# A change to a kernel

A Trainium2 kernel in raw Bass for eight cores. Each change is traced through the code before it is run; then its result is given, and at the end why.

## The reference

~~~python
import jax, jax.numpy as jnp
from jax import lax
import numpy as np
D_MODEL = 2048
BATCH = 16
SEQ = 2048
DEPTH = 2
WIDTH_POOL = D_MODEL // 4
WIDTH_CONV = (3 * D_MODEL) // 8
WIDTH_SGU = D_MODEL - WIDTH_POOL - WIDTH_CONV
POOL_WINDOWS = (2, 4, 8, 16)
N_POOL_GROUPS = len(POOL_WINDOWS)
POOL_GROUP_DIM = WIDTH_POOL // N_POOL_GROUPS
CONV_WIDTH = 31
N_SGU_HEADS = 6
SGU_HEAD_DIM = WIDTH_SGU // N_SGU_HEADS
CHUNK = 128
D_FF = 4 * D_MODEL
IN_WIDTH = WIDTH_POOL + 2 * WIDTH_CONV + 2 * WIDTH_SGU
N_MOD = 6
LN_EPS = 1e-5
ALPHA = (2.0 * DEPTH) ** 0.25
BETA = (8.0 * DEPTH) ** -0.25
MOD_INIT = 0.5
kernel_name = 'hybrid_pool_conv_sgu_deepnorm_block'
def _layer_norm(x, g, b):
    xf = x.astype(jnp.float32)
    mu = jnp.mean(xf, axis=-1, keepdims=True)
    var = jnp.mean(jnp.square(xf - mu), axis=-1, keepdims=True)
    y = (xf - mu) * lax.rsqrt(var + LN_EPS)
    return (y * g.astype(jnp.float32) + b.astype(jnp.float32)).astype(x.dtype)
def _causal_mean_minus_self(a, window):
    S = a.shape[1]
    af = a.astype(jnp.float32)
    cs = jnp.cumsum(af, axis=1)
    lagged = jnp.pad(cs, ((0, 0), (window, 0), (0, 0)))[:, :S]
    count = jnp.minimum(jnp.arange(1, S + 1, dtype=jnp.float32), float(window))
    mean = (cs - lagged) / count[None, :, None]
    return (mean - af).astype(a.dtype)
def _pool_mixer(a, w_grp, ls):
    B, S, _ = a.shape
    a = a.reshape(B, S, N_POOL_GROUPS, POOL_GROUP_DIM)
    pooled = jnp.stack([_causal_mean_minus_self(a[:, :, g], w) for g, w in enumerate(POOL_WINDOWS)], axis=2)
    y = jnp.einsum('bsgc,gcd->bsgd', pooled, w_grp)
    return y.reshape(B, S, WIDTH_POOL) * ls
def _conv_module(val, gate, conv_w, conv_b, ln_g, ln_b):
    h = val * jax.nn.sigmoid(gate)
    h = lax.conv_general_dilated(
        h, conv_w[:, None, :].astype(h.dtype), window_strides=(1,),
        padding=[(CONV_WIDTH - 1, 0)],
        dimension_numbers=('NWC', 'WIO', 'NWC'),
        feature_group_count=WIDTH_CONV) + conv_b
    h = _layer_norm(h, ln_g, ln_b)
    return jax.nn.silu(h)
def _sgu(z, w_s, b_s, ln_g, ln_b):
    z = jax.nn.gelu(z, approximate=False)
    u, v = jnp.split(z, 2, axis=-1)
    v = _layer_norm(v, ln_g, ln_b)
    B, S, _ = v.shape
    n_chunks = S // CHUNK
    v = v.reshape(B, n_chunks, CHUNK, N_SGU_HEADS, SGU_HEAD_DIM)
    mask = jnp.tril(jnp.ones((CHUNK, CHUNK), dtype=w_s.dtype))
    v = jnp.einsum('hts,bnshd->bnthd', w_s * mask, v) + b_s.T[:, :, None]
    return u * v.reshape(B, S, WIDTH_SGU)
def setup_inputs(seed: int = 0) -> dict:
    key = jax.random.key(seed)
    ks = jax.random.split(key, 24)
    f32 = jnp.float32
    nrm = lambda k, shape, s: jax.random.normal(k, shape, f32) * s
    L, D = DEPTH, D_MODEL
    return {
        'x': nrm(ks[0], (BATCH, SEQ, D), 1.0),
        'c': nrm(ks[1], (BATCH, D), 1.0),
        'w_mod': nrm(ks[2], (L, D, N_MOD * D), MOD_INIT * D ** -0.5),
        'b_mod': nrm(ks[3], (L, N_MOD * D), 0.02),
        'w_in': nrm(ks[4], (L, D, IN_WIDTH), D ** -0.5),
        'w_pool': nrm(ks[5], (L, N_POOL_GROUPS, POOL_GROUP_DIM, POOL_GROUP_DIM), POOL_GROUP_DIM ** -0.5),
        'ls_pool': 1.0 + nrm(ks[6], (L, WIDTH_POOL), 0.02),
        'conv_w': nrm(ks[7], (L, CONV_WIDTH, WIDTH_CONV), CONV_WIDTH ** -0.5),
        'conv_b': nrm(ks[8], (L, WIDTH_CONV), 0.02),
        'ln_conv_g': 1.0 + nrm(ks[9], (L, WIDTH_CONV), 0.02),
        'ln_conv_b': nrm(ks[10], (L, WIDTH_CONV), 0.02),
        'w_sgu': nrm(ks[11], (L, N_SGU_HEADS, CHUNK, CHUNK), CHUNK ** -0.5),
        'b_sgu': 1.0 + nrm(ks[12], (L, N_SGU_HEADS, CHUNK), 0.02),
        'ln_sgu_g': 1.0 + nrm(ks[13], (L, WIDTH_SGU), 0.02),
        'ln_sgu_b': nrm(ks[14], (L, WIDTH_SGU), 0.02),
        'w_out': nrm(ks[15], (L, D, D), BETA * D ** -0.5),
        'ln_mix_g': 1.0 + nrm(ks[16], (L, D), 0.02),
        'ln_mix_b': nrm(ks[17], (L, D), 0.02),
        'w_ff1': nrm(ks[18], (L, D, D_FF), D ** -0.5),
        'w_ff2': nrm(ks[19], (L, D_FF, D), BETA * D_FF ** -0.5),
        'ln_ff_g': 1.0 + nrm(ks[20], (L, D), 0.02),
        'ln_ff_b': nrm(ks[21], (L, D), 0.02),
    }
def reference(x, c, w_mod, b_mod, w_in, w_pool, ls_pool, conv_w, conv_b, ln_conv_g, ln_conv_b,
              w_sgu, b_sgu, ln_sgu_g, ln_sgu_b, w_out, ln_mix_g, ln_mix_b,
              w_ff1, w_ff2, ln_ff_g, ln_ff_b):
    c_act = jax.nn.silu(c)
    split_at = [WIDTH_POOL, WIDTH_POOL + WIDTH_CONV, WIDTH_POOL + 2 * WIDTH_CONV]
    for l in range(DEPTH):
        mod = c_act @ w_mod[l] + b_mod[l]
        sh_m, sc_m, g_m, sh_f, sc_f, g_f = [m[:, None, :] for m in jnp.split(mod, N_MOD, axis=-1)]
        h = x * (1.0 + sc_m) + sh_m
        p = h @ w_in[l]
        a, val, gate, z = jnp.split(p, split_at, axis=-1)
        y_pool = _pool_mixer(a, w_pool[l], ls_pool[l])
        y_conv = _conv_module(val, gate, conv_w[l], conv_b[l], ln_conv_g[l], ln_conv_b[l])
        y_sgu = _sgu(z, w_sgu[l], b_sgu[l], ln_sgu_g[l], ln_sgu_b[l])
        y = jnp.concatenate([y_pool, y_conv, y_sgu], axis=-1) @ w_out[l]
        x = _layer_norm(ALPHA * x + g_m * y, ln_mix_g[l], ln_mix_b[l])
        h = x * (1.0 + sc_f) + sh_f
        f = jnp.square(jax.nn.relu(h @ w_ff1[l])) @ w_ff2[l]
        x = _layer_norm(ALPHA * x + g_f * f, ln_ff_g[l], ln_ff_b[l])
    return x
~~~

## The kernel

This version passes the check below. Parts that the changes do not touch are left out, as marked.

~~~python
import numpy as np
import concourse.bass as bass
import concourse.mybir as mybir
from concourse.bass_utils import run_bass_kernel_spmd
from contextlib import ExitStack
F32 = mybir.dt.float32
BF16 = mybir.dt.bfloat16
U8 = mybir.dt.uint8
I32 = mybir.dt.int32
F32R = mybir.dt.float32r
AF = mybir.ActivationFunctionType
ALU = mybir.AluOpType
D = 2048
KC = 16
T = 512
# ... lines 16 to 36 left out
HALO = 16
HW = 64 + HALO
# ... lines 39 to 44 left out
    def __init__(self, space, lo, hi, name=""):
        self.space, self.lo, self.hi, self.name = space, lo, hi, name
# ... lines 47 to 57 left out
class Eng:
    def __init__(self, h, sem, is_pe=False):
        self.h, self.sem, self.is_pe = h, sem, is_pe
        self.known = {}
class K:
    def __init__(self, nc, es):
        self.nc, self.es = nc, es
        self.dry = False
        self.eng = {}
        for name, h in (("pe", nc.tensor), ("act", nc.scalar), ("dve", nc.vector),
                        ("pool", nc.gpsimd), ("sp", nc.sync)):
            self.eng[name] = Eng(h, self.newsem("e_" + name), is_pe=(name == "pe"))
    def newsem(self, name):
        return Sem(self.es.enter_context(self.nc.semaphore(name)))
    def _waits(self, E, reads, writes):
        deps = {}
        def add(tk):
            s, v = tk
            if deps.get(s, 0) < v:
                deps[s] = v
# ... lines 78 to 87 left out
        for s, v in deps.items():
            if s is E.sem and E.is_pe:
# ... lines 90 to 94 left out
    def op(self, eng, fn, reads=(), writes=(), inc=True):
        if self.dry:
            return None
        E = self.eng[eng]
        self._waits(E, reads, writes)
        ins = fn()
        v = E.sem.count + 1
        if inc:
            ins.then_inc(E.sem.h, 1)
            E.sem.count += 1
        for R in reads:
            if R.r.get(E.sem, 0) < v:
                R.r[E.sem] = v
        for R in writes:
            R.w = (E.sem, v)
            R.r = {}
        return ins
    def dma(self, q, out, in_, reads, writes, sem, **kw):
# ... lines 113 to 117 left out
        ins.then_inc(sem.h, 16)
        sem.count += 16
        for R in reads:
            R.r[sem] = sem.count
        for R in writes:
            R.w = (sem, sem.count)
# ... lines 124 to 128 left out
class Buf:
    def __init__(self, arena_ap, lo, nbytes, name):
        self.a, self.lo, self.nbytes, self.name = arena_ap, lo, nbytes, name
        self.reg = Region("sb", lo, lo + nbytes, name)
        self._subs = {}
    def v(self, dt, lo=0, n=None):
        esz = 4 if dt in (F32, I32, F32R) else (2 if dt == BF16 else 1)
        if n is None:
            n = (self.nbytes - lo) // esz
        return self.a[:, self.lo + lo:self.lo + lo + n * esz].bitcast(dt)
    def sub(self, lo, nbytes):
        key = (lo, nbytes)
        if key not in self._subs:
            self._subs[key] = Region("sb", self.lo + lo, self.lo + lo + nbytes, f"{self.name}[{lo}]")
        return self._subs[key]
class Bg:
    def __init__(self, items, s0, s1):
        self.items, self.s0, self.s1, self.done = items, s0, s1, 0
    def pump(self, i):
        want = len(self.items) * (i + 1 - self.s0) / float(self.s1 - self.s0)
        while self.done < len(self.items) and self.done < want:
            self.items[self.done]()
            self.done += 1
    def flush(self):
        while self.done < len(self.items):
            self.items[self.done]()
            self.done += 1
def build_program(npair):
# ... lines 157 to 159 left out
        return nc.dram_tensor(name, shape, dt, kind=kind).ap()
# ... lines 161 to 173 left out
    xp_d = dram("xp", [ntile * 128, KC * T], F32, "Internal")
    hs_d = dram("hs", [12 * 128, T], BF16, "Internal")
    cs_d = dram("cs", [6 * 128, 2 * T], BF16, "Internal")
    Region._all = {}
    es = ExitStack()
    with es:
        k = K(nc, es)
        ARENA = 225088
        arena = es.enter_context(nc.sbuf_tensor("arena", [128, ARENA], U8))[:, :]
        psum = es.enter_context(nc.psum_tensor("ps", [128, 8 * 512], F32))[:, :]
        banks = [psum[:, i * 512:(i + 1) * 512] for i in range(8)]
        bank_r = [Region("ps", i * 2048, (i + 1) * 2048, f"bank{i}") for i in range(8)]
        SUMB, SQB = 6, 7
        st = {}
        def nextbank():
            i = st["rr"] % 6
            st["rr"] += 1
            return banks[i], bank_r[i]
        cur = [0]
        def alloc(name, nbytes):
            lo = (cur[0] + 63) // 64 * 64
            cur[0] = lo + nbytes
            assert cur[0] <= ARENA, (name, cur[0])
# ... lines 197 to 203 stand in the diff
        uo = [U0]
        def ualloc(name, nbytes):
            lo = (uo[0] + 63) // 64 * 64
            uo[0] = lo + nbytes
            assert uo[0] <= U0 + USIZE, (name, uo[0] - U0)
            return Buf(arena, lo, nbytes, name)
        Y = [ualloc("yA", 16384), ualloc("yB", 16384)]
        HG = [ualloc("hgA", 48 * HW * 2), ualloc("hgB", 48 * HW * 2)]
# ... lines 212 to 218 stand in the diff
        ACQ = [alloc("acqA", 2048), alloc("acqB", 2048)]
        SQ = [alloc(f"sq{i}", 2048) for i in range(2)]
        IOTA = Buf(arena, SQ[0].lo, 512, "iota")
        IOTF = Buf(arena, SQ[1].lo, 512, "iotf")
        FT = [alloc(f"ft{i}", 576 * 4) for i in range(2)]
        ONEF = alloc("onef", 512)
        ONEB = alloc("oneb", 256)
        WMT = alloc("wmt", 768 * 2)
        WPB = alloc("wpb", 512 * 2)
        CH = alloc("ch", 768 * 4)
        PP = alloc("pp", NPP * 4)
        DER = alloc("der", 6 * L_ALL * 32 * 4)
        INVC = alloc("invc", 256)
        CW = [Buf(arena, Y[i].lo + 10240, CE * 2, f"cw{i}") for i in range(2)]
# ... lines 233 to 238 stand in the diff
        SMALL = [alloc(f"small{i}", 128) for i in range(8)]
        SM2 = alloc("sm2", 64)
        C2 = alloc("c2", 128)
        C2B = alloc("c2b", 64)
        BMD = alloc("bmd", NGC * 4)
        CST = alloc("cst", 16)
        ppo = {}
        o = 0
        for nm, n in PPN:
            ppo[nm] = (o, n)
# ... lines 249 to 251 left out
            a = o + l * per + i0
            return PP.v(F32)[:, a:a + n]
        csem = k.newsem("csem")
        NRS = 8
        ringsem = [k.newsem(f"ring{i}") for i in range(NRS)]
        ringsw = [k.newsem(f"ringsw{i}") for i in range(NRS)]
        stsem = [k.newsem(f"wst{i}") for i in range(NRS)]
        cvsem = [k.newsem(f"cv{i}") for i in range(2)]
        cvsw = [k.newsem(f"cvsw{i}") for i in range(2)]
        cvst = [k.newsem(f"cvst{i}") for i in range(2)]
# ... lines 262 to 268 stand in the diff
        cst = CST.v(F32)
        onef, oneb = ONEF.v(F32), ONEB.v(BF16)
        xT = [b_.v(F32).rearrange("p (k t) -> p k t", t=T) for b_ in X]
        hT = [b_.v(BF16).rearrange("p (k t) -> p k t", t=T) for b_ in HT]
        yT = [b_.v(BF16).rearrange("p (k t) -> p k t", t=T) for b_ in Y]
        h1T = [b_.v(BF16).rearrange("p (k t) -> p k t", t=T) for b_ in H1]
        UV = arena[:, U0:U0 + USIZE].bitcast(BF16)
        hg0 = HG[0].lo - U0
        assert HG[1].lo - HG[0].lo == 48 * HW * 2
        hg = UV[:, hg0 // 2:hg0 // 2 + 2 * 48 * HW].rearrange("p (b g t) -> p b g t", b=2, t=HW)
        vln = [b_.v(BF16).rearrange("p (b f) -> p b f", f=768) for b_ in VLN]
        aT = [b_.v(F32) for b_ in AT]
        ft = [b_.v(F32) for b_ in FT]
        a8s = [v.rearrange("q (p s) -> q p s", s=72) for v in aT]
        f8s = [v.rearrange("q (p s) -> q p s", s=72) for v in ft]
        sq = [b_.v(F32) for b_ in SQ]
        acc, acq = [b_.v(F32) for b_ in ACC], [b_.v(F32) for b_ in ACQ]
# ... lines 286 to 288 left out
        ahalo = AHALO.v(F32).rearrange("p (b g t) -> p b g t", b=2, t=16)
        hhalo = HHALO.v(BF16).rearrange("p (b g t) -> p b g t", b=2, t=4)
        invc = INVC.v(F32)
# ... lines 292 to 294 left out
        def xr(b, kc):
            return X[b].sub(kc * 2048, 2048)
        def hr(b, kc):
            return HT[b].sub(kc * 1024, 1024)
        def yr(b, kc):
            return Y[b].sub(kc * 1024, 1024)
# ... lines 301 to 304 left out
        SHM, S1M, GMA, SHF, S1F, GFA = range(6)
# ... lines 306 to 311 left out
        def dr(kind, g):
            if (kind, g) not in dreg:
                n = len(dreg)
                dreg[(kind, g)] = Region("dram", n, n + 1, f"{kind}{g}")
            return dreg[(kind, g)]
# ... lines 317 to 327 left out
        def ring_fill():
            if k.dry:
                return
            while ring["issued"] < len(order):
                kind, g = order[ring["issued"]]
# ... lines 333 to 336 left out
                lo = min(spots, key=lambda a: ring["last"].get(a, -1))
# ... lines 338 to 349 left out
                else:
# ... lines 351 to 358 left out
                    else:
                        k.dma("sp", buf.v(BF16), b_d[rows, :], [dr(kind, g)], [buf.reg], ringsem[s])
# ... lines 361 to 363 left out
        def w_get(kind, g):
# ... lines 365 to 373 left out
            if i in ring["st"]:
                out, kind_, g_, s = ring["st"].pop(i)
                k.dma("sp", out, buf.v(BF16), [buf.reg], [dr(kind_, g_)], stsem[s])
# ... lines 377 to 385 left out
        def mm16(wv, e0, wreg, rhs, rregs, bank, bankr, ks=range(KC)):
# ... lines 387 to 392 left out
        def setup():
            for buf, src in ((C2, c2_d), (BMD, bmod_d), (PP, pp_d)):
                k.dma("sp", buf.v(F32), src, [], [buf.reg], csem)
# ... lines 396 to 476 left out
        def x_load(ph, b, q):
            r0 = (b * npair + ph[2]) * 128
            src, rr = xsrc(ph, b, q)
            k.dma("sp", X[b].v(F32, q * 8192, 2048), src[r0:r0 + 128, q * 2048:(q + 1) * 2048],
                  rr, [xr(b, q * 4 + j) for j in range(4)], x0sem[b * 4 + q])
        def x_park(ph, b, q):
            r0 = (b * npair + ph[2]) * 128
            last = ph[0] == "F" and ph[1] == L_ALL - 1
            k.dma("act", (y_d if last else xp_d)[r0:r0 + 128, q * 2048:(q + 1) * 2048], X[b].v(F32, q * 8192, 2048),
                  [xr(b, q * 4 + j) for j in range(4)],
                  [dr("y" if last else "xp", (b * npair + ph[2]) * 4 + q)], psem[b * 4 + q])
        def h_op(b, l, msc, msh, kc, src, srcr, eng="act"):
            rr = [srcr, derr(msc, l, kc), derr(msh, l, kc)]
# ... lines 490 to 497 left out
        def h_items(b, l, msc, msh):
            return [lambda kc=kc: h_op(b, l, msc, msh, kc, xT[b][:, kc, :], xr(b, kc)) for kc in range(KC)]
        def hstream_items(ph):
            seq = [(b, kc) for b in range(2) for kc in range(KC)]
            msc, msh = (S1M, SHM) if ph[0] == "M" else (S1F, SHF)
            def ld(i):
                b, kc = seq[i]
                r0 = (b * npair + ph[2]) * 128
                src, rr = xsrc(ph, b, kc // 4)
                k.dma("sp", ft[i % 2][:, 0:T], src[r0:r0 + 128, kc * T:(kc + 1) * T],
                      rr, [FT[i % 2].reg], xsem[i % 2])
            def use(i):
                b, kc = seq[i]
                h_op(b, ph[1], msc, msh, kc, ft[i % 2][:, 0:T], FT[i % 2].reg)
# ... lines 512 to 514 left out
        def ln_stats_items(b, nfeat, ec, fp):
            inv = 1.0 / nfeat
            def sa():
                k.op("pe", lambda: nc.tensor.matmul(banks[SUMB], lhsT=onef, rhs=acc[b], start=True, stop=True),
                     [ONEF.reg, ACC[b].reg], [bank_r[SUMB]])
                k.op("pe", lambda: nc.tensor.matmul(banks[SQB], lhsT=onef, rhs=acq[b], start=True, stop=True),
                     [ONEF.reg, ACQ[b].reg], [bank_r[SQB]])
            def sb():
                k.op("act", lambda: nc.scalar.activation(out=acc[b], in_=banks[SUMB], func=AF.Square, scale=inv),
                     [bank_r[SUMB]], [ACC[b].reg])
            def sc():
                k.op("dve", lambda: nc.vector.scalar_tensor_tensor(
                    out=acc[b], in0=banks[SQB], scalar=inv, in1=acc[b], op0=ALU.mult, op1=ALU.subtract),
                    [bank_r[SQB], ACC[b].reg], [ACC[b].reg])
                k.op("act", lambda: nc.scalar.activation(out=acc[b], in_=acc[b], func=AF.Sqrt,
# ... lines 530 to 564 stand in the diff
                op0=ALU.mult, op1=ALU.add), [bankr, xr(b, oc), derr(gm, l, oc)], [xr(b, oc)])
            if not stat:
                return
            if oc == 0:
                k.op("act", lambda: nc.scalar.activation(out=acq[b], in_=xT[b][:, 0, :], func=AF.Square),
                     [xr(b, 0)], [ACQ[b].reg])
                return
            k.op("act", lambda: nc.scalar.activation(out=sq[i], in_=xT[b][:, oc, :], func=AF.Square),
                 [xr(b, oc)], [SQ[i].reg])
            p0, r0 = (xT[b][:, 0, :], xr(b, 0)) if oc == 1 else (acc[b], ACC[b].reg)
            k.op("pool", lambda: nc.gpsimd.tensor_tensor(out=acc[b], in0=p0, in1=xT[b][:, oc, :], op=ALU.add),
                 [r0, xr(b, oc)], [ACC[b].reg])
            k.op("pool", lambda: nc.gpsimd.tensor_tensor(out=acq[b], in0=acq[b], in1=sq[i], op=ALU.add),
                 [ACQ[b].reg, SQ[i].reg], [ACQ[b].reg])
        def phase(pi_):
            kind, l, p = phases[pi_]
            first = p == 0
            prev = phases[pi_ - 1] if pi_ else None
            nxt = phases[pi_ + 1] if pi_ + 1 < len(phases) else None
            ticks, att, bgs = [], {}, []
            def at(t, fn):
                att.setdefault(t, []).append(fn)
            hold = {}
            def shared(key, kind, g, begin, end, body):
                if begin:
                    hold[key] = w_get(kind, g)
                if k.dry:
# ... lines 592 to 594 left out
                if end:
                    w_free(w)
            def in_chunk(b, unit, half, evict, begin, end):
                def body(w):
                    bank, bankr = nextbank()
                    mm16(w[1].v(BF16), half * 2048, w[1].reg, lambda kc: hT[b][:, kc, :],
                         lambda kc: hr(b, kc), bank, bankr)
                    evict(bank, bankr)
                shared("in", "w", l * NU + unit, begin, end, body)
            def ev_gate(b, c):
                def f(bank, bankr):
# ... lines 606 to 622 stand in the diff
                      hs_d[r0:r0 + 128, :].rearrange("q (g s) -> q g s", s=64),
                      [dr("hs", b * 6 + c)], [hgr(b, c)], hrsem[b * 6 + c])
            def hg_halo():
# ... lines 626 to 634 stand in the diff
                k.op("dve", lambda: nc.vector.tensor_copy(
                    out=hg[:, b, g, 0:16].rearrange("q g (j t) -> q g j t", t=4)[:, :, :, 1:4],
                    in_=hg[:, b, g, HW - 16:HW].rearrange("q g (j t) -> q g j t", t=4)[:, :, :, 0:3]),
# ... lines 638 to 644 stand in the diff
                cnt = fetched.get(("c", g), 0)
                fetched[("c", g)] = cnt + 1
                if k.dry:
                    return
                buf, i = CW[u % 2], u % 2
                rows = slice(g * 128, (g + 1) * 128)
                if cnt <= need_of("c", g):
                    k.dma("pool", buf.v(BF16), wcv_d[rows, :], [], [buf.reg], cvsw[i], max_dma_last_dim=8192)
                else:
                    k.dma("sp", buf.v(BF16), wcvb_d[rows, :], [dr("c", g)], [buf.reg], cvsem[i])
                cstore[u] = cnt == need_of("c", g)
            def conv(u):
                if k.dry:
# ... lines 658 to 661 left out
                if cstore[u]:
                    g = l * NCV + u
                    k.dma("sp", wcvb_d[g * 128:(g + 1) * 128, :], wv, [cw.reg], [dr("c", g)], cvst[u % 2])
                bank, bankr = nextbank()
                for gi in range(4):
                    g = u * 4 + gi
                    for d in range(5):
                        e0 = (gi * 5 + d) * 128
                        k.op("pe", lambda gi=gi, g=g, d=d, e0=e0: nc.tensor.matmul(
                            bank[:, gi * 128:(gi + 1) * 128], lhsT=wv[:, e0:e0 + 128],
                            rhs=hg[:, :, g, HALO - 4 * d:HW - 4 * d], start=(d == 0), stop=(d == 4)),
                            [cw.reg, hgr(0, c), hgr(1, c)], [bankr], inc=(gi == 3 and d == 4))
                i = u % 2
                k.op("dve", lambda: nc.vector.tensor_tensor(
                    out=CO[i].v(BF16).rearrange("q (g t) -> q g t", t=128),
                    in0=bank.rearrange("q (g t) -> q g t", t=128),
                    in1=ppv("cb", l, u * 4, 4).unsqueeze(2).to_broadcast([128, 4, 128]), op=ALU.add),
                    [bankr, PP.reg], [CO[i].reg])
            def cs_store(u):
                c, i = u // 2, u % 2
                k.dma("sp", cs_d[c * 128:(c + 1) * 128, i * 512:(i + 1) * 512], CO[i].v(BF16),
                      [CO[i].reg], [dr("cs", u)], cwsem[i])
            def yc_load(b, c):
                k.dma("sp", yT[b][:, 4 + c, :].rearrange("q (p s) -> q p s", s=64),
                      cs_d[c * 128:(c + 1) * 128, :].rearrange(
                          "(p c) (g b s) -> (c g) p b s", p=8, g=8, b=2)[:, :, b, :],
                      [dr("cs", 2 * c), dr("cs", 2 * c + 1)], [yr(b, 4 + c)], crsem[b * 6 + c])
            def csb(b, c):
                o = (SQ, AT)[b][c % 2]
                return o.v(BF16, (c // 2 % 2) * 1024, 512), o.sub((c // 2 % 2) * 1024, 1024)
            def csq(b, c):
                v, vr = csb(b, c)
                k.op("act", lambda: nc.scalar.activation(out=v, in_=yT[b][:, 4 + c, :], func=AF.Square),
                     [yr(b, 4 + c)], [vr])
            def cstats(b, c):
                v, vr = csb(b, c)
                k.op("pe", lambda: nc.tensor.matmul(banks[SUMB], lhsT=oneb, rhs=yT[b][:, 4 + c, :],
                                                   start=(c == 0), stop=(c == 5)),
                     [ONEB.reg, yr(b, 4 + c)], [bank_r[SUMB]], inc=(c == 5))
                k.op("pe", lambda: nc.tensor.matmul(banks[SQB], lhsT=oneb, rhs=v, start=(c == 0), stop=(c == 5)),
# ... lines 702 to 709 stand in the diff
                    o = cnb(b, c)
                    ov = o.v(F32, 0, T)
# ... lines 712 to 719 stand in the diff
                    o = cnb(b, c)
                    k.op("act", lambda c=c, o=o: nc.scalar.activation(
                        out=yT[b][:, 4 + c, :], in_=o.v(F32, 0, T), func=AF.Silu,
# ... lines 723 to 777 stand in the diff
                bank, bankr = nextbank()
                k.op("pe", lambda: nc.tensor.matmul(bank, lhsT=wpb[:, g, :], rhs=yT[b][:, g, :], start=True,
                                                   stop=True), [WPB.reg, yr(b, g)], [bankr])
                k.op("act", lambda: nc.scalar.activation(
                    out=yT[b][:, g, :], in_=bank, func=AF.Identity, scale=ppv("ls", l, g), bias=0.0),
                    [bankr, PP.reg], [yr(b, g)])
            def vgs(b, tb, i):
                if i == 0:
                    return Y[b].v(F32, 10240 + tb * 1024, 256), Y[b].sub(10240 + tb * 1024, 1024)
                if i == 1:
                    return HG[b].v(F32, tb * 1024, 256), HG[b].sub(tb * 1024, 1024)
                return VGR[b].v(F32), VGR[b].reg
            def zv(b, tb, i):
                def body(w):
                    wv = w[1].v(BF16)
                    bank, bankr = nextbank()
                    for kc in range(KC):
                        k.op("pe", lambda kc=kc: nc.tensor.matmul(
                            bank[:, 0:256], lhsT=hT[b][:, kc, tb:T:4],
                            rhs=wv[:, kc * 256:(kc + 1) * 256], start=(kc == 0), stop=(kc == KC - 1)),
                            [w[1].reg, hr(b, kc)], [bankr], inc=(kc == KC - 1))
# ... lines 799 to 860 left out
            def ff1(b, j, begin, end):
                def body(w):
# ... lines 863 to 869 left out
                    k.op("dve", lambda: nc.vector.scalar_tensor_tensor(
                        out=h1T[b][:, j % 32, :], in0=bank, scalar=0.0, in1=ft[f][:, 0:T], op0=ALU.is_gt,
                        op1=ALU.mult), [bankr, FT[f].reg], [h1r(b, j % 32)])
# ... lines 873 to 880 left out
            if kind == "M":
                for c in range(6):
                    for half, ev in ((0, ev_gate), (1, ev_val)):
                        for b in range(2):
                            ticks.append(lambda b=b, c=c, half=half, ev=ev: in_chunk(
                                b, U_GV + c, half, ev(b, c), half == 0 and b == 0, half == 1 and b == 1))
                    for b in range(2):
                        at(4 * c + 3 + b, lambda b=b, c=c: hs_store(b, c))
                        at(4 * c + 6, lambda b=b, c=c: hg_load(b, c))
                        at(4 * c + 9, lambda b=b, c=c: hg_fill(b, c))
                    for j in range(2):
                        at(4 * c + 10 + 2 * j, lambda c=c, j=j: conv(2 * c + j))
                        at(4 * c + 11 + 2 * j, lambda c=c, j=j: cs_store(2 * c + j))
                    for b in range(2):
                        at(4 * c + 14, lambda b=b, c=c: yc_load(b, c))
                for u in range(NCV):
                    at(max(u + 1, 2 * u + 6), lambda u=u: conv_fetch(u))
                at(33, hg_save)
                for g in range(4):
# ... lines 900 to 905 stand in the diff
                        for b in range(2):
                            ticks.append(lambda b=b, tb=tb, i=i: zv(b, tb, i))
                            if i == 2:
                                at(49 + 2 * tb + b, lambda b=b, tb=tb: zfin(b, tb))
                for h in range(0, 6, 2):
                    for b in range(2):
                        for h_ in (h, h + 1):
                            ticks.append(lambda b=b, h=h_: in_chunk(
                                b, U_ZU + h // 2, h % 2, ev_zu(b, h), h % 2 == 0 and b == 0, h % 2 == 1 and b == 1))
                            at(min(67, len(ticks)), lambda b=b, h=h_: sgu(b, h))
# ... lines 916 to 929 stand in the diff
                    bgs.append(Bg(ln_mix_items(0, l), 84, 99))
                else:
                    for oc in range(KC):
                        for b in range(2):
                            ticks.append(lambda b=b, oc=oc: out_chunk(
                                b, oc, oc % 2 == 0 and b == 0, oc % 2 == 1 and b == 1))
                    bgs.append(Bg(hstream_items(nxt), 69, 98))
                assert len(ticks) == 100
                xl = (30, 60)
                own = pi_ == 0
                hg_halo()
            else:
                own = prev == ("M", l, p)
                if own:
                    bgs.append(Bg(ln_mix_items(1, l), 0, 14))
                    for j in range(16):
                        ticks.append(lambda j=j: ff1(0, j, j % 2 == 0, j % 2 == 1))
                for j in range(16 if own else 0, 32):
                    for b in range(2):
                        ticks.append(lambda b=b, j=j: ff1(
                            b, j, j % 2 == 0 and b == 0, j % 2 == 1 and b == 1))
                if own:
                    for j in range(16):
                        ticks.append(lambda j=j: ff1(1, j, j % 2 == 0, j % 2 == 1))
                assert len(ticks) == 64
                for oc in range(KC):
                    for b in range(2):
                        ticks.append(lambda b=b, oc=oc: ff2(b, oc, 0, b == 0, b == 1))
                for j in range(32, 64):
                    for b in range(2):
                        ticks.append(lambda b=b, j=j: ff1(
                            b, j, j % 2 == 0 and b == 0, j % 2 == 1 and b == 1))
                assert len(ticks) == 160
                if nxt is None:
                    for b in range(2):
                        for oc in range(KC):
                            ticks.append(lambda b=b, oc=oc: ff2(b, oc, 1, True, True))
                    bgs.append(Bg(pend_items(pi_, 0), 176, 190))
                else:
                    for oc in range(KC):
                        for b in range(2):
                            ticks.append(lambda b=b, oc=oc: ff2(b, oc, 1, b == 0, b == 1))
                    bgs.append(Bg(hstream_items(nxt), 160, 190))
# ... lines 973 to 979 stand in the diff
                at(20, lambda: layer_consts(0))
            if phases[pi_] == ("M", 0, 1):
                bgs.append(Bg(mod_items(range(24, 40)), 24, 82))
            if kind == "F" and l == 0:
                nf = [q for q in phases if q[0] == "F" and q[1] == 0]
                fi = nf.index(phases[pi_])
                if fi == 0:
                    bgs.append(Bg(mod_items(range(40, 48)), 16, 60))
                if fi == 1:
                    bgs.append(Bg(mod_items(range(48, 72) if npair > 2 else range(48, 96)), 20, 158))
                if fi == 2:
                    bgs.append(Bg(mod_items(range(72, 96)), 20, 158))
                if fi == npair - 1:
                    bgs.append(Bg([lambda g=g: precast("w", NU + g) for g in range(U_F1)]
                                  + [lambda g=g: precast("z", 3 + g) for g in range(3)]
                                  + [lambda g=g: precast("c", NCV + g) for g in range(NCV)], 20, 158))
                    at(159, lambda: layer_consts(1))
            for t, f in enumerate(ticks):
# ... lines 998 to 1000 left out
                for b_ in bgs:
                    if t >= b_.s0:
                        b_.pump(t)
            for b_ in bgs:
                b_.flush()
            assert not att or max(att) < len(ticks)
# ... lines 1007 to 1030 left out
        for dry in (True, False):
# ... lines 1032 to 1040 left out
def _units_for_layer(w_in, conv_w, w_out, w_ff1, w_ff2):
# ... lines 1042 to 1061 left out
    for d in range(5):
        for pi in range(8):
            for po in range(8):
                lag = 8 * d + po - pi
# ... lines 1066 to 1070 left out
def _prep_shared(inp):
# ... lines 1072 to 1084 left out
    names = dict(lncg="ln_conv_g", lncb="ln_conv_b", lnsg="ln_sgu_g", lnsb="ln_sgu_b", ls="ls_pool",
                 lnmg="ln_mix_g", lnmb="ln_mix_b", lnfg="ln_ff_g", lnfb="ln_ff_b")
# ... lines 1087 to 1119 left out
~~~

## The check

Each version is built for the chip and then run in the instruction-level simulator with its race detector on. The run must end, and the outputs must be finite and agree with the reference within bounds. A version can fail by a data race, a semaphore race, a deadlock, NaN or inf, wrong values, a read of memory that it has not written, or a refusal by the build. The simulator fills memory that was never written with NaN and refuses most reads of bytes that still belong to an earlier tile.

## Change 1, to the kernel above

~~~diff
--- before.py
+++ after.py
@@ -197,7 +197,7 @@
             return Buf(arena, lo, nbytes, name)
         X = [alloc("xA", 32768), alloc("xB", 32768)]
         HT = [alloc("hA", 16384), alloc("hB", 16384)]
-        USIZE = 71168
+        USIZE = 72192
         U0 = (cur[0] + 63) // 64 * 64
         UB = alloc("u", USIZE)
         H1 = [Buf(arena, U0, 32768, "h1A"), Buf(arena, U0 + 32768, 32768, "h1B")]
@@ -212,7 +212,7 @@
         VLN = [ualloc("vlnA", 4 * 768 * 2), ualloc("vlnB", 4 * 768 * 2)]
         VGR = [ualloc(f"vg{i}", 1024) for i in range(2)]
         AT = [ualloc("aA", 576 * 4), ualloc("aB", 576 * 4)]
-        HP = [ualloc("hpA", 1024), ualloc("hpB", 1024)]
+        HP = [ualloc(f"hp{i}", 1024) for i in range(3)]
         CO = [ualloc("co0", 1024), ualloc("co1", 1024)]
         RG = alloc("ring", RING)
         ACC = [alloc("accA", 2048), alloc("accB", 2048)]
@@ -233,6 +233,8 @@
         cstore = {}
         VGP = Buf(arena, VGR[0].lo, 2048, "vgp")
         HPP = Buf(arena, HP[0].lo, 2048, "hpp")
+        COP = Buf(arena, CO[0].lo, 2048, "cop")
+        assert CO[1].lo == CO[0].lo + 1024
         assert VGR[1].lo == VGR[0].lo + 1024 and HP[1].lo == HP[0].lo + 1024
         AHALO = alloc("ahalo", 2 * 64 * 4)
         HHALO = alloc("hhalo", 2 * 48 * 4 * 2)
@@ -262,7 +264,7 @@
         x0sem = [k.newsem(f"x0s{i}") for i in range(8)]
         xsem = [k.newsem(f"xs{i}") for i in range(2)]
         psem = [k.newsem(f"ps{i}") for i in range(8)]
-        hwsem = [k.newsem(f"hw{i}") for i in range(2)]
+        hwsem = [k.newsem(f"hw{i}") for i in range(3)]
         hrsem = [k.newsem(f"hr{i}") for i in range(12)]
         cwsem = [k.newsem(f"cw{i}") for i in range(2)]
         crsem = [k.newsem(f"cr{i}") for i in range(12)]
@@ -530,35 +532,39 @@
                                                         bias=cst[:, ec:ec + 1], scale=1.0),
                      [ACC[b].reg, CST.reg], [ACC[b].reg])
             def sd():
-                k.op("dve", lambda: nc.vector.reciprocal(out=banks[SQB], in_=acc[b]), [ACC[b].reg], [bank_r[SQB]])
+                k.op("dve", lambda: nc.vector.reciprocal(out=acc[b], in_=acc[b]), [ACC[b].reg], [ACC[b].reg])
             return ([sa] if fp else []) + [sb, sc, nop, sd]
-        def main_ln_items(b, l, gname, bname, after):
+        def main_ln_items(b, l, gname, bname, after, eng):
             items = [nop] + ln_stats_items(b, float(D), 1, True)
             def norm(kc):
                 k.op("dve", lambda: nc.vector.scalar_tensor_tensor(
                     out=xT[b][:, kc, :], in0=banks[SUMB], scalar=-1.0 / D, in1=xT[b][:, kc, :],
                     op0=ALU.mult, op1=ALU.add), [xr(b, kc), bank_r[SUMB]], [xr(b, kc)])
-                k.op("dve", lambda: nc.vector.tensor_tensor(
-                    out=xT[b][:, kc, :], in0=banks[SQB], in1=xT[b][:, kc, :], op=ALU.mult),
-                    [xr(b, kc), bank_r[SQB]], [xr(b, kc)])
+                h = nc.vector if eng == "dve" else nc.gpsimd
+                k.op(eng, lambda: h.tensor_tensor(
+                    out=xT[b][:, kc, :], in0=acc[b], in1=xT[b][:, kc, :], op=ALU.mult),
+                    [xr(b, kc), ACC[b].reg], [xr(b, kc)])
             def aff(kc):
                 k.op("act", lambda: nc.scalar.activation(
                     out=xT[b][:, kc, :], in_=xT[b][:, kc, :], func=AF.Identity,
                     scale=ppv(gname, l, kc), bias=ppv(bname, l, kc)), [xr(b, kc), PP.reg], [xr(b, kc)])
+                if after[kc] is not None:
+                    after[kc]()
+            lag = 1 if eng == "dve" else 2
             for kc in range(KC):
-                items.append(lambda kc=kc: (norm(kc), aff(kc)))
-                if after[kc] is not None:
-                    items.append(after[kc])
+                items.append(lambda kc=kc: (norm(kc), aff(kc - lag) if kc >= lag else None))
+            for kc in range(KC - lag, KC):
+                items.append(lambda kc=kc: aff(kc))
             return items
         def ln_mix_items(b, l):
-            return main_ln_items(b, l, "lnmg", "lnmb", h_items(b, l, S1F, SHF))
-        def pend_items(i, b):
+            return main_ln_items(b, l, "lnmg", "lnmb", h_items(b, l, S1F, SHF), "dve")
+        def pend_items(i, b, eng="dve"):
             kind, l, p = phases[i]
             after = [None] * KC
             for q in range(4):
                 after[q * 4 + 3] = lambda q=q: x_park(phases[i], b, q)
             g, be = ("lnmg", "lnmb") if kind == "M" else ("lnfg", "lnfb")
-            return main_ln_items(b, l, g, be, after)
+            return main_ln_items(b, l, g, be, after, eng)
         def resid(b, l, gm, oc, bank, bankr, i, stat):
             k.op("dve", lambda: nc.vector.scalar_tensor_tensor(
                 out=xT[b][:, oc, :], in0=bank, scalar=dsc(gm, l, oc, b), in1=xT[b][:, oc, :],
@@ -606,17 +612,22 @@
                     k.op("act", lambda: nc.scalar.activation(out=ft[b][:, 0:T], in_=bank, func=AF.Sigmoid),
                          [bankr], [FT[b].reg])
                 return f
+            def hp(b, c):
+                i = (2 * c + b) % 3
+                return HP[i], hwsem[i]
             def ev_val(b, c):
                 def f(bank, bankr):
+                    o = hp(b, c)[0]
                     k.op("dve", lambda: nc.vector.tensor_tensor(
-                        out=HP[b].v(BF16), in0=bank, in1=ft[b][:, 0:T], op=ALU.mult),
-                        [bankr, FT[b].reg], [HP[b].reg])
+                        out=o.v(BF16), in0=bank, in1=ft[b][:, 0:T], op=ALU.mult),
+                        [bankr, FT[b].reg], [o.reg])
                 return f
             def hs_store(b, c):
+                o, sem = hp(b, c)
                 r0 = (b * 6 + c) * 128
                 k.dma("sp", hs_d[r0:r0 + 128, :].rearrange("(p c) (g s) -> (c g) p s", p=8, g=8),
-                      HP[b].v(BF16).rearrange("q (p s) -> q p s", s=64),
-                      [HP[b].reg], [dr("hs", b * 6 + c)], hwsem[b])
+                      o.v(BF16).rearrange("q (p s) -> q p s", s=64),
+                      [o.reg], [dr("hs", b * 6 + c)], sem)
             def hg_load(b, c):
                 r0 = (b * 6 + c) * 128
                 k.dma("sp", hg[:, b, c * 8:c * 8 + 8, HALO:HW],
@@ -626,9 +637,9 @@
                 for b in range(2):
                     rr = [hgr(b, c) for c in range(6)]
                     if first:
-                        k.op("pool", lambda: nc.gpsimd.memset(hg[:, b, :, 0:HALO:4], 0.0), [], rr)
+                        k.op("dve", lambda: nc.vector.memset(hg[:, b, :, 0:HALO:4], 0.0), [], rr)
                     else:
-                        k.op("pool", lambda: nc.gpsimd.tensor_copy(out=hg[:, b, :, 0:HALO:4], in_=hhalo[:, b]),
+                        k.op("dve", lambda: nc.vector.tensor_copy(out=hg[:, b, :, 0:HALO:4], in_=hhalo[:, b]),
                              [HHALO.sub(b * 384, 384)], rr)
             def hg_fill(b, c):
                 g = slice(c * 8, c * 8 + 8)
@@ -638,7 +649,7 @@
                     [hgr(b, c)], [hgr(b, c)])
             def hg_save():
                 for b in range(2):
-                    k.op("pool", lambda: nc.gpsimd.tensor_copy(out=hhalo[:, b], in_=hg[:, b, :, HW - 13:HW:4]),
+                    k.op("dve", lambda: nc.vector.tensor_copy(out=hhalo[:, b], in_=hg[:, b, :, HW - 13:HW:4]),
                          [hgr(b, c) for c in range(6)], [HHALO.sub(b * 384, 384)])
             def conv_fetch(u):
                 g = l * NCV + u
@@ -702,8 +713,8 @@
                      [ONEB.reg, vr], [bank_r[SQB]], inc=True)
             def cnb(b, c):
                 if b == 0:
-                    return [ACC[0], ACQ[0], ACC[1], ACQ[1], SQ[0], SQ[1]][c]
-                return [ACC[1], ACQ[1], AT[0], AT[1], VGP, HPP][c]
+                    return [ACQ[0], ACC[1], ACQ[1], SQ[0], SQ[1], HPP][c]
+                return [ACQ[1], AT[0], AT[1], VGP, HPP, COP][c]
             def conv_ln_items(b):
                 items = ln_stats_items(b, 768.0, 0, False)
                 def nrm(c):
@@ -712,8 +723,8 @@
                     k.op("dve", lambda: nc.vector.scalar_tensor_tensor(
                         out=ov, in0=banks[SUMB], scalar=-1.0 / 768.0, in1=yT[b][:, 4 + c, :],
                         op0=ALU.mult, op1=ALU.add), [yr(b, 4 + c), bank_r[SUMB]], [o.reg])
-                    k.op("dve", lambda: nc.vector.tensor_tensor(out=ov, in0=banks[SQB], in1=ov, op=ALU.mult),
-                         [o.reg, bank_r[SQB]], [o.reg])
+                    k.op("dve", lambda: nc.vector.tensor_tensor(out=ov, in0=acc[b], in1=ov, op=ALU.mult),
+                         [o.reg, ACC[b].reg], [o.reg])
                 return items + [lambda c=c: nrm(c) for c in range(6)]
             def conv_act(b):
                 for c in range(6):
@@ -723,55 +734,59 @@
                         scale=ppv("lncg", l, c), bias=ppv("lncb", l, c)), [o.reg, PP.reg], [yr(b, 4 + c)])
             def ev_a(b, g):
                 def f(bank, bankr):
-                    ahr = AHALO.sub((b * 4 + g) * 64, 64)
-                    ah = ahalo[:, b, g].rearrange("q (p s) -> q p s", s=2)
                     a8 = a8s[b]
-                    if first:
-                        k.op("pool", lambda: nc.gpsimd.memset(a8[:, :, 0:8:4], 0.0), [], [AT[b].reg])
-                    else:
-                        k.op("pool", lambda: nc.gpsimd.tensor_copy(out=a8[:, :, 0:8:4], in_=ah),
-                             [ahr], [AT[b].reg])
                     k.op("act", lambda: nc.scalar.activation(
                         out=a8[:, :, 8:72], in_=bank.rearrange("q (p s) -> q p s", s=64), func=AF.Copy),
                         [bankr, AT[b].reg], [AT[b].reg])
-                    k.op("dve", lambda: nc.vector.tensor_copy(
-                        out=a8[:, :, 0:8].rearrange("q p (j t) -> q p j t", t=4)[:, :, :, 1:4],
-                        in_=a8[:, :, 64:72].rearrange("q p (j t) -> q p j t", t=4)[:, :, :, 0:3]),
-                        [AT[b].reg], [AT[b].reg])
-                    w = 2 << g
-                    src, srcr = a8, AT[b].reg
-                    def add(dst, dstr, src, srcr, po, so, pi, si, np_, ns):
-                        k.op("dve", lambda: nc.vector.tensor_tensor(
-                            out=dst[:, po:po + np_, so:so + ns], in0=src[:, po:po + np_, so:so + ns],
-                            in1=src[:, pi:pi + np_, si:si + ns], op=ALU.add), [srcr, dstr], [dstr])
-                    c = 1
-                    i = 0
-                    while c < w:
-                        dst, dstr = f8s[i % 2], FT[i % 2].reg
-                        if c < 8:
-                            add(dst, dstr, src, srcr, c, 0, 0, 0, 8 - c, 72)
-                            add(dst, dstr, src, srcr, 0, 4, 8 - c, 0, c, 68)
-                        else:
-                            add(dst, dstr, src, srcr, 0, 8, 0, 4, 8, 64)
-                        src, srcr = dst, dstr
-                        c *= 2
-                        i += 1
-                    y8 = yT[b][:, g, :].rearrange("q (p s) -> q p s", s=64)
-                    k.op("dve", lambda: nc.vector.scalar_tensor_tensor(
-                        out=y8, in0=src[:, :, 8:72], scalar=1.0 / w, in1=a8[:, :, 8:72],
-                        op0=ALU.mult, op1=ALU.subtract), [srcr, AT[b].reg], [yr(b, g)])
-                    if first:
-                        sm8 = SM2.v(F32).rearrange("q (p s) -> q p s", s=2)
-                        k.op("dve", lambda: nc.vector.tensor_tensor(
-                            out=sm8, in0=src[:, :, 8:16:4],
-                            in1=invc[:, g * 16:(g + 1) * 16].rearrange("q (p s) -> q p s", s=2),
-                            op=ALU.mult), [srcr, INVC.reg], [SM2.reg])
-                        k.op("dve", lambda: nc.vector.tensor_tensor(
-                            out=y8[:, :, 0:8:4], in0=sm8, in1=a8[:, :, 8:16:4], op=ALU.subtract),
-                            [SM2.reg, AT[b].reg], [yr(b, g)])
-                    k.op("pool", lambda: nc.gpsimd.tensor_copy(out=ah, in_=a8[:, :, 67:72:4]),
-                         [AT[b].reg], [ahr])
                 return f
+            def pool_a(b, g):
+                if k.dry:
+                    return
+                ahr = AHALO.sub((b * 4 + g) * 64, 64)
+                ah = ahalo[:, b, g].rearrange("q (p s) -> q p s", s=2)
+                a8 = a8s[b]
+                if first:
+                    k.op("dve", lambda: nc.vector.memset(a8[:, :, 0:8:4], 0.0), [], [AT[b].reg])
+                else:
+                    k.op("dve", lambda: nc.vector.tensor_copy(out=a8[:, :, 0:8:4], in_=ah),
+                         [ahr], [AT[b].reg])
+                k.op("dve", lambda: nc.vector.tensor_copy(
+                    out=a8[:, :, 0:8].rearrange("q p (j t) -> q p j t", t=4)[:, :, :, 1:4],
+                    in_=a8[:, :, 64:72].rearrange("q p (j t) -> q p j t", t=4)[:, :, :, 0:3]),
+                    [AT[b].reg], [AT[b].reg])
+                w = 2 << g
+                src, srcr = a8, AT[b].reg
+                def add(dst, dstr, src, srcr, po, so, pi, si, np_, ns):
+                    k.op("dve", lambda: nc.vector.tensor_tensor(
+                        out=dst[:, po:po + np_, so:so + ns], in0=src[:, po:po + np_, so:so + ns],
+                        in1=src[:, pi:pi + np_, si:si + ns], op=ALU.add), [srcr, dstr], [dstr])
+                c = 1
+                i = 0
+                while c < w:
+                    dst, dstr = f8s[i % 2], FT[i % 2].reg
+                    if c < 8:
+                        add(dst, dstr, src, srcr, c, 0, 0, 0, 8 - c, 72)
+                        add(dst, dstr, src, srcr, 0, 4, 8 - c, 0, c, 68)
+                    else:
+                        add(dst, dstr, src, srcr, 0, 8, 0, 4, 8, 64)
+                    src, srcr = dst, dstr
+                    c *= 2
+                    i += 1
+                y8 = yT[b][:, g, :].rearrange("q (p s) -> q p s", s=64)
+                k.op("dve", lambda: nc.vector.scalar_tensor_tensor(
+                    out=y8, in0=src[:, :, 8:72], scalar=1.0 / w, in1=a8[:, :, 8:72],
+                    op0=ALU.mult, op1=ALU.subtract), [srcr, AT[b].reg], [yr(b, g)])
+                if first:
+                    sm8 = SM2.v(F32).rearrange("q (p s) -> q p s", s=2)
+                    k.op("dve", lambda: nc.vector.tensor_tensor(
+                        out=sm8, in0=src[:, :, 8:16:4],
+                        in1=invc[:, g * 16:(g + 1) * 16].rearrange("q (p s) -> q p s", s=2),
+                        op=ALU.mult), [srcr, INVC.reg], [SM2.reg])
+                    k.op("dve", lambda: nc.vector.tensor_tensor(
+                        out=y8[:, :, 0:8:4], in0=sm8, in1=a8[:, :, 8:16:4], op=ALU.subtract),
+                        [SM2.reg, AT[b].reg], [yr(b, g)])
+                k.op("dve", lambda: nc.vector.tensor_copy(out=ah, in_=a8[:, :, 67:72:4]),
+                     [AT[b].reg], [ahr])
             def pmm(b, g):
                 if k.dry:
                     return
@@ -900,6 +915,7 @@
                     for b in range(2):
                         ticks.append(lambda b=b, g=g: in_chunk(
                             b, U_A + g // 2, g % 2, ev_a(b, g), g % 2 == 0 and b == 0, g % 2 == 1 and b == 1))
+                        at(25 + 2 * g + b, lambda b=b, g=g: pool_a(b, g))
                         at(32 + 2 * g + b, lambda b=b, g=g: pmm(b, g))
                 for i in range(3):
                     for tb in range(4):
@@ -916,14 +932,15 @@
                 for c in range(6):
                     at(35 + c, lambda c=c: csq(0, c))
                     at(38 + c, lambda c=c: cstats(0, c))
-                    at(52 + c, lambda c=c: csq(1, c))
-                    at(54 + c, lambda c=c: cstats(1, c))
+                    at(54 + c, lambda c=c: csq(1, c))
+                    at(57 + c, lambda c=c: cstats(1, c))
                 at(57, lambda: conv_act(0))
-                at(67, lambda: conv_act(1))
+                sep = nxt == ("F", l, p)
+                at(72 if sep else 68, lambda: conv_act(1))
                 assert len(ticks) == 68
                 bgs.append(Bg(conv_ln_items(0), 44, 51))
-                bgs.append(Bg(conv_ln_items(1), 60, 67))
-                if nxt == ("F", l, p):
+                bgs.append(Bg(conv_ln_items(1), 63, 70 if sep else 67))
+                if sep:
                     for b in range(2):
                         for oc in range(KC):
                             ticks.append(lambda b=b, oc=oc: out_chunk(b, oc, oc % 2 == 0, oc % 2 == 1))
@@ -973,7 +990,8 @@
                 assert len(ticks) == 192
                 xl = (44, 60)
             if not own:
-                bgs.append(Bg(pend_items(pi_ - 1, 0) + pend_items(pi_ - 1, 1), 0, 34 if kind == "M" else 40))
+                eng = "pool" if kind == "M" and prev[0] == "F" else "dve"
+                bgs.append(Bg(pend_items(pi_ - 1, 0, eng) + pend_items(pi_ - 1, 1, eng), 0, 30 if kind == "M" else 40))
                 bgs.append(Bg([lambda b=b, q=q: x_load(phases[pi_], b, q) for b in range(2) for q in range(4)], *xl))
             if phases[pi_] == ("M", 0, 0):
                 bgs.append(Bg(mod_items(range(16, 24)), 22, 64))
~~~

### Trace

1. Hunks in order.
- `USIZE` 71168 to 72192.
- `HP` goes from two to three 1024-byte buffers; `hwsem` from 2 to 3.
- New alias `COP` over `CO[0..1]`.
- `sd` writes the reciprocal into `acc[b]` instead of `banks[SQB]`.
- `main_ln_items` gains `eng`, multiplies by `acc[b]` on DVE or Pool, and runs `aff` 1 or 2 items later with `after[kc]` inside it.
- `hp(b, c)` rotates three buffers for `ev_val` and `hs_store`.
- `hg_halo` and `hg_save` move from Pool to DVE.
- `cnb` gets new lists; `nrm` reads `acc[b]`.
- `ev_a` splits into an ACT copy plus `pool_a` at tick `25 + 2*g + b`.
- `csq(1)`, `cstats(1)`, `conv_act(1)`, LN(1) and the pend window change ticks.

2. Does the U region hold the new layout? Y 32768, HG 2*7680 = 15360 (48128), VLN 12288 (60416), VGR 2048 (62464), AT 4608 (67072), HP 3072 (70144), CO 2048 (72192). Every size is a multiple of 64, so no padding appears. The sum equals `USIZE` exactly and the assert holds. `VGR[1]`, `HP[1]` and `CO[1]` each follow their neighbour by 1024, so the three layout asserts hold.

3. Does the arena still fit? X and HT take 98304, U brings 170496, ACC/ACQ 8192, SQ 4096, FT 4608: 187392. The small buffers from ONEF to CH add 6400: 193792. DER (two layers) 1536, INVC 256, halos 1280, SMALL 1024, SM2 64, C2 and C2B 192, CST 16 and BMD, if NGC is 96, 384: 198544. That leaves 26544 for RING and PP. `RING` and `NPP` are on left-out lines. Three 8192-byte weight units would leave 1968 for PP. The total cannot be formed from print; nothing printed contradicts a fit.

4. HP rotation. With n = 2c+b, `ev_val` is in tick 4c+2+b and `hs_store` at 4c+3+b. First trips: n=0 uses slot 0 in tick 2 and is stored at 3; n=1 slot 1, tick 3, stored at 4; n=2 slot 2, tick 6, stored at 7; n=3 slot 0, tick 7. Middle: n=6 (c=3,b=0) slot 0, tick 14, stored at 15. Last: n=11 slot 2, tick 23, stored at 24. The store always precedes reuse in program order, whether attachments run before or after the tick body (that line is left out). Could two DMAs share a semaphore in flight? The store of n=3 reads data whose `ev_val` had to wait for the store of n=0, because `o.reg` is in its writes and `R.r[sem]` records the store. So `hwsem[0]` holds 16 complete before 32 is started. The warning in the Trainium skill's DMA page on two DMAs sharing a semaphore is therefore met.

5. Reciprocal in place. `sb` writes `acc[b]`, `sc` subtracts and takes the root into it, `sd` inverts it. All name `ACC[b].reg`. Does anything rewrite `acc[b]` while it is the multiplier? For the main LN in M, the window 0..30 precedes any conv LN write at 44. In a non-own F the window ends at 40, before `ff2` at 64. In a `sep` phase, b=0 statistics are issued in 68..83, and `ln_mix_items(0)` starts at 84 while b=1 uses `acc[1]`. In the last phase b=0 ends at 175 and its LN starts at 176. No clobber.

6. Pool multiply: `nc.gpsimd.tensor_tensor` takes `acc[b]` and `xT`, both SBUF fp32. The old SQB operand would have been illegal there, since the Trainium skill's PSUM page says GpSimd cannot touch PSUM; the operand moved out of it. `norm` still reads SUMB, but on DVE. The chain DVE, Pool, ACT passes through `xr(b, kc)` at each hop.

7. Lagged affine. With `lag = 1`: item 0 is norm(0), item 1 is norm(1), aff(0), item 15 is norm(15), aff(14), then aff(15). With lag 2: item 2 is norm(2), aff(0); the tail issues aff(14), aff(15). All 16 appear once. `after[3]` parks quarter 0 after aff(0..3), all issued by then. In `h_items` the call for kc follows aff(kc). With lag 2 the pend counts are 6+16+2 = 24 per half, 48 in total; `pump(29)` wants 48*30/30, so all are issued before `x_load` starts at 30. `ln_mix_items(1)` ends at pump(13), before `ff1(1, ...)` in tick 17.

8. Halo moves. `memset` and `tensor_copy` on DVE use the same views and regions, and a strided bf16 SBUF output has no restriction in play. `hg_save` at 33 follows the last load at 26 and precedes `vgs` i=1, which overwrites HG from tick 40.

9. `pool_a`. `ev_a(b, g)` is tick 24+2g+b; `pool_a` at 25+2g+b; the next `ev_a(b, g+1)` is tick 26+2g+b. For g=0,b=0: 24, 25, 26. Last, g=3,b=1: 31, 32. So AT[b] is neither read early nor overwritten early. Are columns 0..7 written before the adds? Memset or halo copy fills 0 and 4; the shift copies 64..66 to 1..3 and 68..70 to 5..7, disjoint ranges. The memset lists only AT in writes, but its wait is on the ACT write, and the following DVE reads come behind it. `ah` is read before it is rewritten at the end. FT is last used by `ev_val` in tick 23, and each call completes its ping-pong before returning. `pmm(b, g)` at 32+2g+b comes seven ticks later.

10. Conv LN scratch, b=0. The ten items run in 44..50. `nrm` writes ACQ0, ACC1, ACQ1, SQ0, SQ1, HPP; ACC[0] holds the inverse deviation and is absent from the list. SQ held `csb(0)` squares, consumed by `cstats(0, 5)` at 43. HPP's last HP store was issued at 23. `conv_act(0)` at 57 reads all six; before then no printed line writes them. `zfin` and `sgu` bodies are left out, so a new use of HPP beside them cannot be read.

11. b=1. `csq(1, c)` at 54..59 writes AT halves; slot reuse c=4 at 58 follows `cstats(1, 0)` at 57. `cstats(1, 5)` is 62; `sb` starts at 63. ACC[1] was `cnb(0, 1)`, read at 57, so free. The list ACQ1, AT0, AT1, VGP, HPP, COP omits ACC[1]. VGP is last used by `zfin` at 56, COP by `cs_store` at 33.

12. Late `conv_act(1)`. Non-sep: nrm ends at pump(66), act at 68, and the first b=1 output tick is 69, which both reads `yT[1]` and writes `acq[1]`. Tick 68 is b=0, so either attachment order is safe. Sep: LN ends at 69, act at 72, b=1 output starts at 84; b=0 residuals touch only acc[0], acq[0] and SQ. SUMB is not rewritten before 84.

13. Names: `eng` in `phase` is set in the `not own` branch, where `prev` exists; `sep` is set and used inside M. Waits refer to earlier-issued work only, so no cycle forms.

14. Weighing: no fault was found. The remaining doubts are the unprinted arena remainder and hidden users of HPP. The riskiest new access is the ACC[1]/ACQ[1] hold up to `at(72 if sep else 68, lambda: conv_act(1))`, which that line closes against tick 69 or 84. The forecast is a pass.

Verdict before the run: it passes the check (chance of passing: 85 in 100).

### Result

The version passed the check. It also gave the right result on a Trainium2 chip.

## Why change 1 passed

A near version gave wrong values:

~~~text
output 0 (16, 2048, 2048): relative error 2.128e-02 (under 2e-2 is asked for); farthest at (5, 1121, 1056): -0.5666658878326416 for -0.230177104473114
~~~

From that version to this one:

~~~diff
--- before.py
+++ after.py
@@ -234,4 +234,6 @@
         VGP = Buf(arena, VGR[0].lo, 2048, "vgp")
         HPP = Buf(arena, HP[0].lo, 2048, "hpp")
+        COP = Buf(arena, CO[0].lo, 2048, "cop")
+        assert CO[1].lo == CO[0].lo + 1024
         assert VGR[1].lo == VGR[0].lo + 1024 and HP[1].lo == HP[0].lo + 1024
         AHALO = alloc("ahalo", 2 * 64 * 4)
@@ -712,6 +714,6 @@
             def cnb(b, c):
                 if b == 0:
-                    return [ACQ[0], ACC[1], ACQ[1], SQ[0], SQ[1], ACC[0]][c]
-                return [ACQ[1], AT[0], AT[1], VGP, HPP, ACC[1]][c]
+                    return [ACQ[0], ACC[1], ACQ[1], SQ[0], SQ[1], HPP][c]
+                return [ACQ[1], AT[0], AT[1], VGP, HPP, COP][c]
             def conv_ln_items(b):
                 items = ln_stats_items(b, 768.0, 0, False)
~~~

The weak place is `nrm(c)`. Its first DVE op writes the centred value to `ov`. Its second, `in0=acc[b], in1=ov`, multiplies by the inverse deviation, which `sd` now leaves in `acc[b]`. So no scratch buffer in `cnb(b, c)` may be `ACC[b]`. The passing lists end in `HPP` for b=0 and `COP` for b=1. `ACC[1]` does appear in the b=0 list, but there the multiplier is `ACC[0]`, and b=1 reaches its own `ACC[1]` only from tick 63, after `conv_act(0)` at 57.

The near version ends the lists in `ACC[0]` and `ACC[1]`. At c=5 the first op overwrites the inverse deviation, and the second squares the centred value instead of normalising it. Chunks 0 to 4 were finished earlier and stay right, so one sixth of the conv features is wrong in each layer. All accesses are ordered through the same region, so no race is reported. The message fits: finite values, relative error 2.128e-02 against 2e-2. It names no buffer, but these lists and the new `COP` are all that differ. The rule comes from the code: a value still to be read must not share bytes with the scratch. The old kernel could use `ACC[0]` and `ACC[1]`, because `sd` put the reciprocal in `banks[SQB]`.

The trace in hindsight. Steps 10 and 11 decided it: "ACC[0] holds the inverse deviation and is absent from the list", and the b=1 list omits `ACC[1]`. Step 14 is false in "ACC[1]/ACQ[1] hold up to `at(72 if sep else 68, lambda: conv_act(1))`": `conv_act(1)` reads ACQ[1] but not ACC[1], whose last b=1 use is `nrm(5)`, at tick 66 or 69. That step therefore ranked a later access above the `cnb` alias that the near version broke. The closings in steps 4 and 13 rest on the body of `_waits`, partly left out. Step 3 guesses `NGC` and the ring size. The result settles the arena fit and the unseen users of `HPP` in `zfin` and `sgu`.

To carry over. When a statistic moves from a PSUM bank into an SBUF buffer, look up that buffer in every scratch list used while the statistic is still to be read, above all in an op pair that writes scratch first and reads the statistic second.
